# A change to a kernel

A Trainium2 kernel in raw Bass. Each change is traced through the code before it is run; then its result is given, and at the end why.

## The inputs

From the reference program:

~~~python
D_MODEL = 1024
BATCH = 1
SEQ = 512
DEPTH = 1
CHUNK = 64
GMLP_BLOCK = 128
GMLP_GROUPS = 8
GMLP_WIDTH = D_MODEL
GMLP_GROUP_WIDTH = GMLP_WIDTH // GMLP_GROUPS
HEAD_DIM = 64
N_HEADS = D_MODEL // HEAD_DIM
N_KV_HEADS = 4
WINDOW = 128
WINDOW_CHUNKS = WINDOW // CHUNK
ATTN_WIDTH = N_HEADS * HEAD_DIM
KV_WIDTH = N_KV_HEADS * HEAD_DIM
IN_SPLITS = (GMLP_WIDTH, GMLP_WIDTH, ATTN_WIDTH, KV_WIDTH, KV_WIDTH, D_MODEL, D_MODEL)
IN_WIDTH = sum(IN_SPLITS)
N_GROUPS = 4
EXPERTS_PER_GROUP = 8
N_EXPERTS = N_GROUPS * EXPERTS_PER_GROUP
TOP_K = 2
D_EXPERT = D_MODEL // 2
EPS = 1e-6
NEG_INF = -1e30
kernel_name = "hybrid_gmlp_swa_hmoe_block"
_drawn_inputs = setup_inputs
def setup_inputs(seed: int = 0) -> dict:
    key = jax.random.key(seed)
    ks = jax.random.split(key, 24)
    f32 = jnp.float32
    L = DEPTH
    def nrm(k, shape, scale):
        return jax.random.normal(k, shape, f32) * scale
    return {
        "x": nrm(ks[0], (BATCH, SEQ, D_MODEL), 1.0),
        "norm_mix_g": 1.0 + nrm(ks[1], (L, D_MODEL), 0.02),
        "w_in": nrm(ks[2], (L, D_MODEL, IN_WIDTH), D_MODEL ** -0.5),
        "gate_bias": nrm(ks[3], (L, 2 * D_MODEL), 0.1),
        "gmlp_ln_g": 1.0 + nrm(ks[4], (L, GMLP_WIDTH), 0.02),
        "gmlp_ln_b": nrm(ks[5], (L, GMLP_WIDTH), 0.02),
        "gmlp_w_s": nrm(ks[6], (L, GMLP_GROUPS, GMLP_BLOCK, GMLP_BLOCK), 0.5 * GMLP_BLOCK ** -0.5),
        "gmlp_b_s": 1.0 + nrm(ks[7], (L, GMLP_GROUPS, GMLP_BLOCK), 0.1),
        "attn_sinks": nrm(ks[8], (L, N_HEADS), 0.5),
        "w_branch_a": nrm(ks[9], (L, GMLP_WIDTH, D_MODEL), GMLP_WIDTH ** -0.5),
        "w_branch_b": nrm(ks[10], (L, ATTN_WIDTH, D_MODEL), ATTN_WIDTH ** -0.5),
        "w_out": nrm(ks[11], (L, D_MODEL, D_MODEL), D_MODEL ** -0.5),
        "norm_ffn_g": 1.0 + nrm(ks[12], (L, D_MODEL), 0.02),
        "w_router_group": nrm(ks[13], (L, D_MODEL, N_GROUPS), D_MODEL ** -0.5),
        "b_router_group": nrm(ks[14], (L, N_GROUPS), 0.01),
        "w_router_expert": nrm(ks[15], (L, D_MODEL, N_EXPERTS), D_MODEL ** -0.5),
        "b_router_expert": nrm(ks[16], (L, N_EXPERTS), 0.01),
        "w_gate": nrm(ks[17], (L, N_EXPERTS, D_MODEL, D_EXPERT), D_MODEL ** -0.5),
        "w_up": nrm(ks[18], (L, N_EXPERTS, D_MODEL, D_EXPERT), D_MODEL ** -0.5),
        "w_down": nrm(ks[19], (L, N_EXPERTS, D_EXPERT, D_MODEL), D_EXPERT ** -0.5),
        "norm_final_g": 1.0 + nrm(ks[20], (D_MODEL,), 0.02),
    }
def setup_inputs(seed=0):
    import zlib
    import numpy as np
    out = dict(_drawn_inputs(seed))
    spreads = {}
    factors = {'gmlp_ln_g': 3.913,
     'gmlp_ln_b': 4.912,
     'attn_sinks': 3.509,
     'b_router_group': 4.166,
     'b_router_expert': 3.314,
     'norm_final_g': 2.95}
    for name, (base, spread) in spreads.items():
        noise = np.random.default_rng([zlib.crc32(name.encode()), seed]).standard_normal(out[name].shape)
        drawn = base * np.exp(spread * noise) if base else spread * noise
        out[name] = __import__('jax').numpy.asarray(drawn.astype(out[name].dtype))
    for name, factor in factors.items():
        out[name] = (out[name] * factor).astype(out[name].dtype)
    return out
~~~

## The kernel

This version passes the check below. Parts that the changes do not touch are left out, as marked.

~~~python
from collections import namedtuple
from contextlib import ExitStack
import numpy as np
import concourse.bass as bass
from concourse import mybir
F32 = mybir.dt.float32
F32R = mybir.dt.float32r
BF16 = mybir.dt.bfloat16
I32 = mybir.dt.int32
ALU = mybir.AluOpType
ACT = mybir.ActivationFunctionType
AX = mybir.AxisListType
P = 128
# ... lines 14 to 17 left out
def build_block(nc, x, norm_mix_g, w_in, gate_bias, gmlp_ln_g, gmlp_ln_b, gmlp_w_s, gmlp_b_s,
# ... lines 19 to 22 left out
    TT = SEQ // P
    KT = D // P
# ... lines 25 to 27 left out
    HD = D // H
# ... lines 29 to 31 left out
    NG = w_router_group.shape[2]
    NE = w_router_expert.shape[2]
    EPG = NE // NG
    DE = w_gate.shape[3]
# ... lines 36 to 40 left out
    NR = NG + NE
# ... lines 42 to 63 left out
    def at(name, shape, dt, kb):
        return nc.alloc_sbuf_tensor_at(name, shape, dt, offset=base + int(kb * KB))
# ... lines 66 to 84 left out
    mgT_hi = at("mgT_hi", [P, KT, SEQ], F32R, 96)
    mgT_lo = at("mgT_lo", [P, KT, SEQ], F32R, 112)
    raw = [at(f"raw{b}", [P, 2048], F32, 128 + 8 * b) for b in range(2)]
    whi = [at(f"whi{b}", [P, 2048], F32R, 144 + 8 * b) for b in range(2)]
    wlo = [at(f"wlo{b}", [P, 2048], F32R, 160 + 8 * b) for b in range(2)]
    kT = [at(f"kT{side}", [P, 2, SEQ], F32, 176 + 4 * side) for side in range(2)]
    probs = [at(f"probs{b}", [P, REP, P], F32, 184 + 2 * b) for b in range(2)]
    va_even = at("va_even", [P, TT, KVW], F32, 188)
    probsT = [at(f"probsT{b}", [P, REP, P], F32, 192 + 2 * b) for b in range(2)]
    merged = at("merged", [P, SEQ], F32, 202)
    wsT = at("wsT", [P, GROUPS, P], F32, 198)
    alibi = at("alibi", [P, 2 * REP, P], F32, 202)
    va_odd = at("va_odd", [P, TT - 1, KVW], F32, 206)
    gbuf = [at(f"gbuf{b}", [P, SEQ], F32, 214 + 2 * b) for b in range(2)]
    vec_rows = at("vec_rows", [5 * KT, P], F32, 214)
    ident = at("ident", [P, P], F32, 218)
    small = at("small", [P, 220], F32, 218.5)
    R = [at(f"R{u}", [P, 8 * DE], F32, kb) for u, kb in enumerate((0, 32, 48, 64, 16, 80, 144, 160))]
    first_gate = at("first_gate", [P, 8 * DE], F32, 8)
    gate_rest = at("gate_rest", [P, 2 * DE], F32, 200)
    first_down = [at(f"first_down{half}", [P, 4 * DE], F32, kb) for half, kb in enumerate((24, 136))]
    hn_hi = at("hn_hi", [P, TT, KT, P], F32R, 96)
    hn_lo = at("hn_lo", [P, TT, KT, P], F32R, 112)
    hg = at("hg", [P, TT, KT, P], F32, 128)
    hgT = [at(f"hgT{j}", [P, KT, 2 * P], F32, 144 + 8 * j) for j in range(2)]
    packT = at("packT", [P, KT, 2 * P], F32, 128)
    y_hi = at("y_hi", [P, D], F32R, 136)
    y_lo = at("y_lo", [P, D], F32R, 140)
    h_tok = at("h_tok", [P, TT, D], F32, 176)
# ... lines 114 to 119 stand in the diff
    onehotT = [at(f"onehotT{b}", [P, SEQ], F32R, kb) for b, kb in enumerate((196, 206))]
    silu_g = at("silu_g", [P, DE], F32, 200)
    actT = at("actT", [P, FT, P], F32, 200)
    act_rows = at("act_rows", [P, FT, P], F32, 202)
    sort_cmp = at("sort_cmp", [P, SORTED, SORTED], F32, 192)
    order_cmp = at("order_cmp", [1, SORTED, SORTED], F32, 192)
    weight_b = at("weight_b", [P, 2 * P], F32, 205)
    row_iota = at("row_iota", [P, 2 * P], F32, 213)
    weight_a = at("weight_a", [P, TT, 2 * P], F32, 214)
    final_g = at("final_g", [P, D], F32, 208)
    result = at("result", [P, TT, D], F32, 32)
    square_of = at("square_of", [P, 8, 512], F32, 0)
    taken = [0]
    def col(n):
        taken[0] += n
        assert taken[0] <= 220
        return small[:, taken[0] - n:taken[0]]
    mix_g, gate_b, ffn_gT, final_gT, sinks = col(KT), col(2 * KT), col(KT), col(KT), col(2 * REP)
    mean_sq, rstd, root_work = col(TT), col(TT), col(TT)
    ln_stats, ln_mv = col(TT * 12), col(TT * 2)
    neg_max, sink_e, denom = ([col(REP) for _ in range(2)] for _ in range(3))
    eps_col, x_root = col(1), col(TT)
    w_first, w_second, row_both = col(TT), col(TT), col(2 * TT)
    row_first, row_second = row_both[:, 0:TT], row_both[:, TT:2 * TT]
    row_weight = [col(1) for _ in range(2)]
    half_sq = ln_stats[:, 0:2 * TT]
    room = [208.0]
    def temp(name, shape, dt=F32):
        n = int(np.prod(shape[1:])) * (2 if dt == BF16 else 4) / KB
# ... lines 149 to 151 left out
    em, rank, beyond = (temp(f"route{i}", [P, TT, NE]) for i in range(3))
# ... lines 153 to 162 left out
    earlier = at("earlier", [P, P], BF16, 199)
# ... lines 164 to 173 left out
    with ctx:
        bank = [ctx.enter_context(nc.psum_tensor(f"bank{i}", [P, 512], F32)) for i in range(8)]
        def sem(name):
            return ctx.enter_context(nc.semaphore(name))
# ... lines 178 to 222 left out
        landed = []
        for c in range(UNITS):
            landed.append((landed[c - 2] if c >= 2 else 0) + 16 * len(units[c]))
        x_loaded, x_reloaded = [sem(f"x_loaded{t}") for t in range(TT)], sem("x_reloaded")
        vecs_loaded = sem("vecs_loaded")
        consts_loaded, late_loaded = sem("consts_loaded"), sem("late_loaded")
        unit_loaded = [sem("unit_loaded0"), sem("unit_loaded1")]
        hi_split, lo_split = sem("hi_split"), sem("lo_split")
        half_used = sem("half_used")
        ident_made, iota_made, route_iotas_made = sem("ident_made"), sem("iota_made"), sem("route_iotas_made")
        vecs_psum = sem("vecs_psum")
        square_summed, vecs_ready = sem("square_summed"), sem("vecs_ready")
        eps_made, x_root_ready, x_normed, first_lo = (sem(n) for n in ("eps_made", "x_root_ready", "x_normed", "first_lo"))
        xnT_psum, xhi_ready, xnT_ready = (sem(n) for n in ("xnT_psum", "xhi_ready", "xnT_ready"))
        act_tile_done, act_tile_read = sem("act_tile_done"), sem("act_tile_read")
        dve_tile_done, gate_used = sem("dve_tile_done"), sem("gate_used")
        wsT_psum, wsT_ready, ln_ready = sem("wsT_psum"), sem("wsT_ready"), sem("ln_ready")
        va_psum, va_ready, kT_cleared = sem("va_psum"), sem("va_ready"), sem("kT_cleared")
        sv_done, sp_ready = sem("sv_done"), sem("sp_ready")
        alibi_ready, scores_done, scores_read, negmax_ready = (
            sem(n) for n in ("alibi_ready", "scores_done", "scores_read", "negmax_ready"))
        exp_done, probs_ready, turned, probsT_ready = (
            sem(n) for n in ("exp_done", "probs_ready", "turned", "probsT_ready"))
        pv_done, att_ready, merged_ready, h_ready = (
            sem(n) for n in ("pv_done", "att_ready", "merged_ready", "h_ready"))
        dve_step = sem("dve_step")
        hsq_summed, hg_ready, hgT_psum, hgT_a, hgT_b, rstd_ready = (
            sem(n) for n in ("hsq_summed", "hg_ready", "hgT_psum", "hgT_a", "hgT_b", "rstd_ready"))
# ... lines 251 to 256 stand in the diff
        over_slot_loaded = [sem(f"over_slot_loaded{s}") for s in range(4)]
        over_pair_free = sem("over_pair_free")
        Line = namedtuple("Line", "row_step onehot_ready pack_done pack_a pack_b gate_done up_done silu_ready rows_ready "
                          "rows_turned actT_ready y_left down_done y_hi_ready y_lo_ready weights_turned "
                          "row_weight_ready onehotT_ready spread_done h_added")
        main = Line(*(sem(name) for name in Line._fields))
        over = Line(*(sem("over_" + name) for name in Line._fields))
        ysq_summed, y_gained, out_stored = sem("ysq_summed"), sem("y_gained"), sem("out_stored")
        final_g_psum, final_g_ready = sem("final_g_psum"), sem("final_g_ready")
        y_mean_ready, y_root_ready = sem("y_mean_ready"), sem("y_root_ready")
        y_rstd_ready, last_spread = sem("y_rstd_ready"), sem("last_spread")
        result_low, result_high = sem("result_low"), sem("result_high")
        ranks_read, first_onehot, first_weights = sem("ranks_read"), sem("first_onehot"), sem("first_weights")
        ordered, spare_loaded = sem("ordered"), sem("spare_loaded")
        gate_half_done, up_half_done, down_half_done = (sem(f"{name}_half_done") for name in ("gate", "up", "down"))
        last_loaded = [sem(f"last_loaded{c}") for c in range(4)]
        def wait_unit_used(eng, c):
            if c < Q:
                if c % 2 == 0:
                    eng.wait_ge(half_used, c // 2 + 1)
                else:
                    eng.wait_ge(act_tile_done, 4 * (c // 2 + 1))
            elif c < GA:
                eng.wait_ge(act_tile_done, 8 + 2 * (c - Q + 1))
            elif c < WO:
                if (c - GA) % 2 == 0:
                    eng.wait_ge(act_tile_done, 28 + (c - GA) + 2)
                else:
# ... lines 285 to 311 left out
        def _(sp):
# ... lines 313 to 320 left out
            def load_half(k, s, w, e, half):
                part = slice(half * 4 * DE, (half + 1) * 4 * DE)
                sp.dma_start(R[2 * (k % 4) + s][:, part].rearrange("p (a n) -> p a n", a=1),
                             w[0, bass.ds(e, 1), :, :].rearrange("a (p c) n -> p a (c n)", p=P)[:, :, part]
# ... lines 325 to 342 left out
            for c in range(2, UNITS - 2):
                load_unit(c)
                if c == GB + 3:
                    sp.wait_ge(att_ready, STEPS)
                    sp.dma_start(h_tok[:, :, :], x[0].rearrange("(t p) d -> p t d", p=P)).then_inc(x_reloaded, 16)
                    for dst, src in ((ffn_g[:, :], norm_ffn_g[0].partition_broadcast(P)),
                                     (w_router[:, :, 0:NG], w_router_group[0].rearrange("(c p) n -> p c n", p=P)),
                                     (w_router[:, :, NG:NR], w_router_expert[0].rearrange("(c p) n -> p c n", p=P)),
                                     (b_router[:, 0:NG], b_router_group[0].partition_broadcast(P)),
                                     (b_router[:, NG:NR], b_router_expert[0].partition_broadcast(P))):
# ... lines 353 to 368 left out
            sp.wait_ge(logits_done, TT)
# ... lines 370 to 387 left out
            for i in range(1, ITERS):
# ... lines 389 to 397 left out
                for m, w in enumerate((w_gate, w_up, w_down)):
                    if i == 1 and m == 0:
                        continue
                    for a in range(n_e // 2):
# ... lines 402 to 430 left out
                        for part, (c0, c1, n0, n1) in enumerate(LAST_PARTS):
                            for s in range(4):
                                sp.dma_start(R[2 * (LAST_STEPS[s // 2] % 4) + s % 2][:, :]
# ... lines 434 to 436 left out
                                             ).then_inc(last_loaded[part], 16)
# ... lines 438 to 443 left out
        def _(pool):
            pool.memset(ident[:, :], 0.0).then_inc(ident_made, 1)
            pool.wait_ge(ident_made, 1)
            pool.affine_select(out=ident[:, :], in_=ident[:, :], compare_op=ALU.not_equal, fill=1.0, base=0,
# ... lines 448 to 472 left out
        def _(pe):
            pe.wait_ge(ident_made, 2)
            pe.wait_ge(vecs_loaded, 16 * 4)
            pe.transpose(bank[0][:, 0:5 * KT], vec_rows[:, :], ident[0:5 * KT, 0:5 * KT]).then_inc(vecs_psum, 1)
            for t in range(TT):
                pe.wait_ge(x_normed, t + 1)
                for k in range(WIDE):
                    mm = pe.transpose(bank[4 + k][:, t * P:(t + 1) * P], xn_tok[:, t, k * P:(k + 1) * P], ident[:, :])
# ... lines 481 to 486 left out
            def wide_unit(c, kh, xT_hi, xT_lo, done, before_last=None):
# ... lines 488 to 490 left out
                for t in range(TT):
# ... lines 492 to 497 left out
                    for k in range(WIDE):
# ... lines 499 to 505 left out
                        ts = slice(t * P, (t + 1) * P)
# ... lines 507 to 515 left out
            def first_unit():
# ... lines 517 to 519 left out
                for k in range(WIDE):
# ... lines 521 to 525 left out
                    for t in range(TT):
                        ts = slice(t * P, (t + 1) * P)
# ... lines 528 to 532 left out
                    for t in range(TT):
                        mm = pe.transpose(bank[4 + k][:, t * P:(t + 1) * P], xn_tok[:, t, (WIDE + k) * P:(WIDE + k + 1) * P],
                                          ident[:, :])
                    mm.then_inc(xnT_psum, 1)
            def tall_tile(c, m, dst, xT_hi, xT_lo, done):
# ... lines 538 to 541 left out
                ms = slice(m * P, (m + 1) * P)
# ... lines 543 to 549 left out
            def attention_slot(s):
# ... lines 551 to 565 left out
                if 3 <= s < STEPS + 3:
# ... lines 567 to 569 left out
                    keys = slice(0, P if n else HD)
# ... lines 571 to 576 left out
                if 2 <= s < STEPS + 2:
                    _, n = step_of(s - 2)
                    keys = slice(0 if n else HD, P)
# ... lines 580 to 582 left out
                    for r in range(REP):
                        mm = pe.transpose(bank[5 + s % 2][0:P if n else HD, r * P:(r + 1) * P], probs[s % 2][:, r, keys], ident[:, :])
                    mm.then_inc(turned, 1)
            for c in range(ZV, Q):
# ... lines 587 to 590 left out
                if c == 1:
                    pe.wait_ge(consts_loaded, 16 * 6)
                    for g in range(GROUPS):
                        mm = pe.transpose(bank[6 + g // 4][:, (g % 4) * P:(g % 4 + 1) * P], ws_nat[:, g, :], ident[:, :])
# ... lines 595 to 598 left out
            for c in range(ZU, GA):
                for m in range(2):
                    g = 2 * (c - ZU) + m
                    act_tile(c, m, 20 + g)
                    if g == 0:
                        pe.wait_ge(wsT_ready, 1)
                        pe.wait_ge(act_tile_read, 20)
                        for j in range(2):
                            for t in range(TT):
                                mm = pe.transpose(bank[6 + j][:, t * P:(t + 1) * P], vaT[:, j, t * P:(t + 1) * P], ident[:, :])
                        mm.then_inc(va_psum, 1)
                        for j in range(2):
                            for t in range(TT - 1):
                                mm = pe.transpose(bank[4 + j][:, t * P:(t + 1) * P],
                                                  vaT[:, j, t * P + HD:(t + 1) * P + HD], ident[:, :])
# ... lines 614 to 628 left out
                        pe.wait_ge(sp_ready, KT)
                    d = 2 * u + m
                    pe.wait_ge(gate_used, 8 + d)
                    tall_tile(GA + 2 * u + 1, m, bank[2][:, :], spT_hi, spT_lo, dve_tile_done)
                    attention_slot(5 + 4 * u + m)
            for u in range(4):
                for m in range(2):
                    act_tile(GB + 2 * u, m, 36 + 2 * u + m)
                for m in range(2):
                    if u == 0 and m == 0:
                        pe.wait_ge(att_ready, STEPS)
                    d = 8 + 2 * u + m
                    pe.wait_ge(gate_used, 8 + d - 1)
                    tall_tile(GB + 2 * u + 1, m, bank[2 + d % 2][:, :], attT_hi, attT_lo, dve_tile_done)
            pe.wait_ge(act_tile_read, 44)
            pe.wait_ge(merged_ready, KT - 1)
            def turn_h(t):
                pe.wait_ge(h_ready, TT + t + 1)
                if t >= 2:
                    pe.wait_ge(hgT_a, t - 1)
                    pe.wait_ge(hgT_b, t - 1)
                for c in range(KT):
                    mm = pe.transpose(bank[4 + 2 * (t % 2) + c // 4][:, (c % 4) * P:(c % 4 + 1) * P],
                                      h_tok[:, t, c * P:(c + 1) * P], ident[:, :])
                mm.then_inc(hgT_psum, 1)
            def route(t):
                pe.wait_ge(hgT_a, t + 1)
                if t < TT - 1:
                    pe.wait_ge(hgT_b, t + 1)
# ... lines 658 to 665 stand in the diff
                    turn_h(t)
            for c in range(WO, UNITS):
# ... lines 668 to 678 stand in the diff
            keep_warm(5)
            pe.wait_ge(route_iotas_made, 10)
            pe.wait_ge(picked_ready, 1)
            pe.wait_ge(h_ready, 2 * TT)
            for t in range(TT):
                dst = bank[5][:, t * NE:(t + 1) * NE]
                pe.matmul(dst, all_ones[:, :], spaced_row[:, :], start=True, stop=False)
                for tp in range(t + 1):
                    mm = pe.matmul(dst, earlier[:, :] if tp == t else all_ones[:, :],
                                   picked[:, tp, :], start=False, stop=(tp == t))
            mm.then_inc(ranks_done, 1)
            for t in range(TT):
                mm = pe.matmul(bank[6][:, 0:NE], all_ones[:, :], picked[:, t, :], start=(t == 0), stop=(t == TT - 1))
            mm.then_inc(ranks_done, 1)
            def gather_first():
                def add_part(part, t, c):
                    last = part is hn_lo and t == TT - 1
                    mm = pe.matmul(bank[PACK_BANKS[c // 2]][:, (c % 2) * 2 * P:(c % 2 + 1) * 2 * P],
                                   part[:, t, c, :], onehot[:, t, :], start=(part is hn_hi and t == 0 and c % 2 == 0),
                                   stop=last, skip_group_check=True)
                    if last and c % 2 == 1:
                        mm.then_inc(main.pack_done, 1)
                def add_high(t):
                    pe.wait_ge(first_onehot, t + 1)
                    pe.wait_ge(hn_hi_ready, t + 1)
                    for c in range(KT):
                        add_part(hn_hi, t, c)
                def add_low(t):
# ... lines 707 to 716 stand in the diff
                    for t in (2, 3):
                        add_part(hn_lo, t, c)
            def gather_rows(line, g):
                pe.wait_ge(line.onehot_ready, g)
                for c in range(KT):
                    for t in range(TT):
                        for part in (hn_hi, hn_lo):
                            mm = pe.matmul(bank[PACK_BANKS[c // 2]][:, (c % 2) * 2 * P:(c % 2 + 1) * 2 * P],
                                           part[:, t, c, :], onehot[:, t, :],
                                           start=(t == 0 and part is hn_hi), stop=(t == TT - 1 and part is hn_lo))
                    if c % 2 == 1:
                        mm.then_inc(line.pack_done, 1)
            def project(line, slots, odd, dst, done, packed=None, half_done=None, part_of=None):
                for slot, loaded in slots:
                    pe.wait_ge((slot_loaded if line is main else over_slot_loaded)[slot], loaded)
                n_e = 2 * len(slots)
                w = P // n_e
                for c in range(KT):
                    if packed is not None and c % 2 == 0:
                        pe.wait_ge(line.pack_b if c // 2 % 2 else line.pack_a, packed + c // 4)
                    for s in range(n_e):
                        mm = pe.matmul(dst[s * w:(s + 1) * w, :], packT[:, c, odd * P + s * w:odd * P + (s + 1) * w],
                                       part_of(s, c) if part_of else R[2 * slots[s // 2][0] + s % 2][:, c * DE:(c + 1) * DE],
                                       start=(c == 0), stop=(c == KT - 1))
                    if half_done is not None and c == KT // 2 - 1:
                        mm.then_inc(half_done, 1)
                mm.then_inc(done, 1)
            def first_gate_part(s, c):
# ... lines 745 to 747 left out
            def turn_weights(line, odd):
                for t in range(TT):
                    mm = pe.transpose(bank[7][:, t * P:(t + 1) * P], weight_a[:, t, odd * P:(odd + 1) * P], ident[:, :])
                mm.then_inc(line.weights_turned, 1)
            def turn_rows(line, i):
                pe.wait_ge(line.rows_ready, i + 1)
                for c in range(FT):
                    mm = pe.transpose(bank[4][:, c * P:(c + 1) * P], act_rows[:, c, :], ident[:, :])
# ... lines 756 to 786 left out
            def project_last_down(slots, part):
                pe.wait_ge(last_loaded[part], 64)
                w = P // 4
                c0, c1, n0, n1 = LAST_PARTS[part]
# ... lines 791 to 809 left out
            def start_final(j):
                n, t, b = FINAL[j]
                pe.matmul(bank[b][:, :], ident[:, :], h_tok[:, t, n * 512:(n + 1) * 512], start=True, stop=False)
# ... lines 813 to 819 left out
            def fill(n, b=3):
                pe.matmul(bank[b][:, 0:n], ident[:, :], h_tok[:, 0, 0:n], start=True, stop=True)
# ... lines 822 to 875 left out
            for k in range(KT):
                mm = pe.matmul(bank[1 if k < 4 else 4][:, (k % 4) * P:(k % 4 + 1) * P],
                               final_gT[:, k:k + 1].to_broadcast([P, P]), ident[:, :], start=True, stop=True)
# ... lines 879 to 915 left out
        def _(act):
# ... lines 917 to 922 left out
            def split_hi(c):
# ... lines 924 to 926 left out
                act.activation(whi[c % 2][:, :], raw[c % 2][:, :], ACT.Copy).then_inc(hi_split, 1)
# ... lines 928 to 935 left out
            def attention_slot(s):
                if 2 <= s < STEPS + 2:
                    _, n = step_of(s - 2)
                    keys = slice(0, P if n else HD)
# ... lines 940 to 942 left out
                    act.activation(probsT[s % 2][keys, :, :], bank[5 + s % 2][keys, :].rearrange("k (r q) -> k r q", r=REP),
                                   ACT.Copy).then_inc(probsT_ready, 1)
# ... lines 945 to 964 left out
            for k in range(KT):
                act.wait_ge(xnT_psum, k + 1)
                act.activation(xnT_hi[:, k, :], bank[4 + k % 4][:, :], ACT.Copy, scale=mix_g[:, k:k + 1]).then_inc(xhi_ready, 1)
# ... lines 968 to 977 left out
            for c in range(Q, ZU):
                start_unit(c)
                for m in range(2):
# ... lines 981 to 984 left out
                    if 8 <= j < 10:
                        act.activation(kT[0][0:HD, j - 8, :], bank[j % 2][0:HD, :], ACT.Copy)
                        act.activation(kT[1][HD:P, j - 8, :], bank[j % 2][HD:P, :], ACT.Copy).then_inc(act_tile_read, 1)
                    else:
                        dst = qT[:, j, :] if j < 8 else vaT[:, j - 10, :]
                        act.activation(dst, bank[j % 2][:, :], ACT.Copy).then_inc(act_tile_read, 1)
# ... lines 991 to 1007 left out
                start_unit(GB + 2 * u)
                for m in range(2):
                    j = 2 * u + m
                    gate_tile(36 + j, ACT.Tanh, bias=gate_b[:, KT + j:KT + j + 1], scale=0.5)
                start_unit(GB + 2 * u + 1)
            for c in range(WO, UNITS):
                start_unit(c)
            def square_h(n, t):
                act.wait_ge(h_ready, TT * n + t + 1)
                if n or t:
                    act.wait_ge(hsq_summed, TT * n + t)
                act.activation(squares[:, :], h_tok[:, t, n * 512:(n + 1) * 512], ACT.Square, scale=float(D) ** -0.5,
                               accum_out=half_sq[:, TT * n + t:TT * n + t + 1]).then_inc(hsq_summed, 1)
            def copy_hgT(t, half):
                act.wait_ge(hgT_psum, t + 1)
                act.activation(hgT[t // 2][:, 4 * half:4 * half + 4, (t % 2) * P:(t % 2 + 1) * P],
                               bank[4 + 2 * (t % 2) + half][:, :].rearrange("p (c q) -> p c q", c=4),
                               ACT.Copy).then_inc(hgT_c if half else hgT_a, 1)
            for t in range(TT):
                square_h(0, t)
            square_h(1, 0)
            square_h(1, 1)
            def scale_h(t):
                act.wait_ge(rstd_ready, t // 2 + 1)
                act.wait_ge(hg_ready, TT + t + 1)
                act.activation(hn_hi[:, t, :, :], hg[:, t, :, :], ACT.Copy, scale=rstd[:, t:t + 1]).then_inc(hn_hi_ready, 1)
            copy_hgT(0, 0)
            copy_hgT(1, 0)
            square_h(1, 2)
# ... lines 1037 to 1045 stand in the diff
            act.activation(gexp[:, :, :], gexp[:, :, :], ACT.Exp).then_inc(route_exp, 1)
            act.wait_ge(route_sub, 2)
            act.activation(r4[5], r4[5], ACT.Exp).then_inc(route_exp, 1)
            def copy_pack(line, g):
                for c in (0, 4):
                    act.wait_ge(line.pack_done, 4 * g + c // 2 + 1)
                    act.activation(packT[:, c:c + 2, :], bank[PACK_BANKS[c // 2]][:, :].rearrange("p (c q) -> p c q", c=2),
                                   ACT.Copy).then_inc(line.pack_a, 1)
            def expert_pair(line, i, odd):
                act.wait_ge(line.gate_done, i + 1)
                act.activation(silu_g[:, :], bank[0][:, :], ACT.Silu).then_inc(line.silu_ready, 1)
                turn_and_scale(line, i, odd)
            def copy_actT(line, i):
                act.wait_ge(line.rows_turned, i + 1)
                act.activation(actT[:, :, :], bank[4][:, :].rearrange("p (c q) -> p c q", c=FT),
                               ACT.Copy).then_inc(line.actT_ready, 1)
            def high_y(line, i, odd, n):
                act.wait_ge((line.y_left, line.down_done)[n], i + 1)
                act.activation(y_hi[:, n * 512:(n + 1) * 512], bank[5 + n][:, :], ACT.Copy,
                               scale=row_weight[odd]).then_inc(line.y_hi_ready, 1)
            def turn_and_scale(line, i, odd):
                copy_actT(line, i)
                act.wait_ge(line.row_weight_ready, i + 1)
                for n in range(2):
                    high_y(line, i, odd, n)
            act.wait_ge(h_ready, 8)
            copy_pack(main, 0)
            for i in range(LAST):
                if i == OVER_AT:
# ... lines 1075 to 1087 left out
            for n in range(2):
                act.activation(final_g[:, n * 512:(n + 1) * 512], bank[1 + 3 * n][:, :], ACT.Copy).then_inc(final_g_ready, 1)
# ... lines 1090 to 1098 left out
            def root_y(pair):
                part = slice(2 * pair, 2 * pair + 2)
                act.wait_ge(y_mean_ready, pair + 1)
                act.activation(x_root[:, part], mean_sq[:, part], ACT.Sqrt).then_inc(y_root_ready, 1)
            def scale_y(j):
                n, t, b = FINAL[j]
                half = result[:, t, n * 512:(n + 1) * 512]
                act.activation(half, half, ACT.Copy, scale=rstd[:, t:t + 1]).then_inc(result_high, 1)
# ... lines 1107 to 1120 left out
        def _(dve):
# ... lines 1122 to 1145 left out
            def make_alibi():
# ... lines 1147 to 1151 left out
                for h in range(H):
                    pair, side, r = h // (2 * REP), h // REP % 2, h % REP
                    half = slice(side * HD, (side + 1) * HD)
                    last = dve.tensor_scalar(alibi[half, pair * REP + r, :], dist[half, :], -slopes[h], None, ALU.mult)
# ... lines 1156 to 1214 left out
            for pair in range(2):
                part = slice(2 * pair, 2 * pair + 2)
                y, value, work = rstd[:, part], mean_sq[:, part], root_work[:, part]
                dve.wait_ge(x_root_ready, pair + 1)
                dve.tensor_scalar(value, value, EPS, None, ALU.add)
                then(dve.reciprocal(y, x_root[:, part]))
# ... lines 1221 to 1225 left out
            def first_low(k):
                cols = slice(k * 512, (k + 1) * 512)
# ... lines 1228 to 1308 left out
                    dve.scalar_tensor_tensor(out=merged[:, :], in0=gbuf[j % 2][:, :], scalar=1.0, in1=bank[2 + j % 2][:, :],
                                             op0=ALU.add, op1=ALU.mult).then_inc(gate_used, 1)
                    dve.wait_ge(gate_used, 16 + j + 1)
                    then(dve.tensor_tensor(merged[:, :], merged[:, :], branch_a[:, j, :], ALU.add))
                    then(dve.tensor_scalar(mgT_hi[:, j, :], merged[:, :], 0.5, None, ALU.mult))
                    dve.scalar_tensor_tensor(out=mgT_lo[:, j, :], in0=merged[:, :], scalar=0.5,
                                             in1=mgT_hi[:, j, :].bitcast(F32), op0=ALU.mult,
                                             op1=ALU.subtract).then_inc(merged_ready, 1)
            def add_h(n, t):
                dve.wait_ge(dve_tile_done, 16 + 4 * n + t + 1)
                part = h_tok[:, t, n * 512:(n + 1) * 512]
                dve.tensor_tensor(part, bank[t][:, :], part, ALU.add).then_inc(h_ready, 1)
            def gain_h(n, t):
                half = slice(n * 512, (n + 1) * 512)
                dve.wait_ge(h_ready, TT * n + t + 1)
                dve.tensor_tensor(hg[:, t, :, n * 64:(n + 1) * 64].rearrange("q c p -> q p c"),
                                  h_tok[:, t, half].rearrange("q (p c) -> q p c", c=KT),
                                  ffn_g[:, half].rearrange("q (p c) -> q p c", c=KT), ALU.mult).then_inc(hg_ready, 1)
            def copy_hgT(t):
                dve.wait_ge(hgT_psum, t + 1)
                dve.tensor_copy(hgT[t // 2][:, 4:8, (t % 2) * P:(t % 2 + 1) * P],
                                bank[5 + 2 * (t % 2)][:, :].rearrange("p (c q) -> p c q", c=4)).then_inc(hgT_b, 1)
            start_unit(WO)
            start_unit(WO + 1)
            dve.wait_ge(x_reloaded, 16)
            for t in range(TT):
                add_h(0, t)
            start_unit(WO + 2)
            dve.wait_ge(lo_split, UNITS)
            dve.wait_ge(late_loaded, 16 * 5)
            dve.tensor_tensor(w_router[:, :, :], w_router[:, :, :], ffn_gT.unsqueeze(2).to_broadcast([P, KT, NR]),
                              ALU.mult).then_inc(router_scaled, 1)
            for t in range(TT):
                gain_h(0, t)
            def norm_h(pair):
                part = slice(2 * pair, 2 * pair + 2)
                dve.wait_ge(hsq_summed, TT + 2 * pair + 2)
                then(dve.tensor_tensor(mean_sq[:, part], half_sq[:, part],
                                       half_sq[:, TT + 2 * pair:TT + 2 * pair + 2], ALU.add))
                inverse_root(rstd[:, part], mean_sq[:, part])
                dve.memset(root_work, 0.0).then_inc(rstd_ready, 1)
            add_h(1, 0)
            gain_h(1, 0)
            add_h(1, 1)
            gain_h(1, 1)
            norm_h(0)
            add_h(1, 2)
            copy_hgT(0)
            copy_hgT(1)
            gain_h(1, 2)
            add_h(1, 3)
            gain_h(1, 3)
            copy_hgT(2)
            norm_h(1)
            def low_h(t):
                dve.wait_ge(hn_hi_ready, t + 1)
# ... lines 1365 to 1372 stand in the diff
                return a[:, 0:n].unsqueeze(1).to_broadcast([P, TT, n])
            dve.wait_ge(late_loaded, 16 * 5)
            for t in range(TT):
                dve.wait_ge(logits_done, t + 1)
                dve.scalar_tensor_tensor(out=logits[:, t, :], in0=bank[t][:, 0:NR], scalar=rstd[:, t:t + 1], in1=b_router[:, :],
                                         op0=ALU.mult, op1=ALU.add).then_inc(logits_ready, 1)
            dve.wait_ge(logits_ready, TT)
            dve.wait_ge(route_iotas_made, 10)
            glog, elog = logits[:, :, 0:NG], logits[:, :, NG:NR]
            gmax, best, p_group, v1, v2, gap = r4[:6]
            sel_a, sel_b = sel[:, 0, :, :], sel[:, 1, :, :]
            work = cand[:, 0, :, :]
            def first_of(values, top, chosen, work, n, op=ALU.is_equal):
                then(dve.tensor_tensor(work, values, wide_t(top, n), ALU.is_equal))
                then(dve.scalar_tensor_tensor(out=work, in0=work, scalar=-64.0, in1=wide_e(expert_iota, n),
                                              op0=ALU.mult, op1=ALU.add))
                then(dve.tensor_reduce(best, work, AX.X, ALU.min))
                then(dve.tensor_tensor(chosen, work, wide_t(best, n), op))
            then(dve.tensor_reduce(gmax, glog, AX.X, ALU.max))
            dve.tensor_tensor(gexp[:, :, :], glog, wide_t(gmax, NG), ALU.subtract).then_inc(route_sub, 1)
            first_of(glog, gmax, gcand[:, :, :], gcand[:, :, :], NG, ALU.is_gt)
            then(dve.scalar_tensor_tensor(out=em[:, :, :].rearrange("p t (g e) -> p t g e", g=NG),
                                          in0=gcand[:, :, :].unsqueeze(3).to_broadcast([P, TT, NG, EPG]), scalar=MASKED,
                                          in1=elog.rearrange("p t (g e) -> p t g e", g=NG), op0=ALU.mult, op1=ALU.add))
            in_group, work_8, first_8, second_8 = (rank[:, :, k * EPG:(k + 1) * EPG] for k in range(4))
            both_8 = beyond[:, :, 0:EPG]
            then(dve.tensor_reduce(in_group, em[:, :, :].rearrange("p t (g e) -> p t e g", g=NG), AX.X, ALU.max))
            then(dve.tensor_reduce(v1, in_group, AX.X, ALU.max))
            first_of(in_group, v1, first_8, work_8, EPG)
# ... lines 1402 to 1412 left out
            in_all_groups(sel_a, first_8).then_inc(choices_spread, 1)
            in_all_groups(sel_b, second_8).then_inc(choices_spread, 1)
            rows_of = row_both.rearrange("p (k t) -> p k t", k=2)
            def pick_rows(values):
                then(dve.tensor_tensor(cand[:, :, :, :], sel[:, :, :, :],
                                       values.unsqueeze(1).to_broadcast([P, 2, TT, NE]), ALU.mult))
                then(dve.tensor_reduce(rows_of, cand[:, :, :, :], AX.X, ALU.add))
            def pick_rows_of(values, t0, t1):
                then(dve.tensor_tensor(cand[:, :, t0:t1, :], sel[:, :, t0:t1, :],
                                       values[:, t0:t1, :].unsqueeze(1).to_broadcast([P, 2, t1 - t0, NE]), ALU.mult))
                then(dve.tensor_reduce(rows_of[:, :, t0:t1], cand[:, :, t0:t1, :], AX.X, ALU.add))
            dve.wait_ge(choices_spread, 2)
            dve.wait_ge(ranks_done, 1)
            ranks = bank[5][:, 0:TT * NE].rearrange("p (t e) -> p t e", t=TT)
            def first_rows(t):
                dve.tensor_scalar(onehot[:, t, :], spaced_iota[:, :], row_first[:, t:t + 1], None,
                                  ALU.is_equal).then_inc(main.row_step, 1)
            def second_rows(t):
                dve.wait_ge(main.row_step, t + 1)
                dve.scalar_tensor_tensor(out=onehot[:, t, :], in0=spaced_iota[:, :], scalar=row_second[:, t:t + 1],
                                         in1=onehot[:, t, :].bitcast(F32), op0=ALU.is_equal,
                                         op1=ALU.add).then_inc(first_onehot, 1)
            pick_rows_of(ranks, 0, 1)
            first_rows(0)
            second_rows(0)
            pick_rows_of(ranks, 1, TT)
            first_rows(1)
            first_rows(2)
            second_rows(1)
# ... lines 1442 to 1448 stand in the diff
                dve.tensor_scalar(v1, gap, 1.0, None, ALU.add)
                then(dve.tensor_reduce(p_group, gexp[:, :, :], AX.X, ALU.add))
                then(dve.tensor_tensor(v1, v1, p_group, ALU.mult))
                then(dve.reciprocal(w_first, v1))
                then(dve.tensor_tensor(w_second, gap, w_first, ALU.mult))
                make_weights(main, spaced_iota, 4)
                dve.memset(root_work, 0.0).then_inc(first_weights, 1)
                then(dve.tensor_copy(rank[:, :, :], ranks))
                dve.wait_ge(ranks_done, 2)
                dve.tensor_copy(count[:, :], bank[6][:, 0:NE]).then_inc(ranks_read, 1)
                dve.wait_ge(ranks_read, 1)
            def make_weights(line, numbers, made):
                for t in range(TT):
                    dve.tensor_scalar(weight_a[:, t, :], numbers[:, :], row_first[:, t:t + 1], w_first[:, t:t + 1],
                                      ALU.is_equal, ALU.mult).then_inc(line.row_step, 1)
                    if t:
                        dve.wait_ge(line.row_step, made + 3 * t)
                    dve.tensor_scalar(weight_b[:, :], numbers[:, :], row_second[:, t:t + 1], w_second[:, t:t + 1],
                                      ALU.is_equal, ALU.mult).then_inc(line.row_step, 1)
                    dve.wait_ge(line.row_step, made + 3 * t + 2)
                    dve.tensor_tensor(weight_a[:, t, :], weight_a[:, t, :], weight_b[:, :], ALU.add).then_inc(line.row_step, 1)
                dve.wait_ge(line.row_step, made + 12)
            def make_onehot(line, g, made):
                make_weights(line, row_iota, made)
                dve.tensor_scalar(onehot[:, :, :], weight_a[:, :, :], 0.0, None, ALU.is_gt).then_inc(line.onehot_ready, 1)
                dve.tensor_scalar(row_both, row_both, -2.0 * P, None, ALU.add).then_inc(line.row_step, 1)
                dve.wait_ge(line.row_step, made + 13)
            def copy_pack(line, g):
                for c in (2, 6):
# ... lines 1478 to 1480 left out
            def sort_experts():
                rest = slice(FIXED, NE)
# ... lines 1483 to 1494 left out
            def final_rows():
                rest = slice(FIXED, NE)
# ... lines 1497 to 1556 left out
            def add_rows(line, i):
                for n in range(2):
                    for t in range(TT):
                        dve.wait_ge(line.spread_done, 8 * i + TT * n + t + 1)
                        part = h_tok[:, t, n * 512:(n + 1) * 512]
                        dve.tensor_tensor(part, bank[SPREAD_BANKS[n][t]][:, :], part, ALU.add).then_inc(line.h_added, 1)
# ... lines 1563 to 1616 left out
            def final_mean(pair):
                part = slice(2 * pair, 2 * pair + 2)
                dve.wait_ge(ysq_summed, 6 + 2 * pair)
                dve.scalar_tensor_tensor(out=mean_sq[:, part], in0=half_sq[:, part], scalar=EPS,
                                         in1=half_sq[:, TT + 2 * pair:TT + 2 * pair + 2], op0=ALU.add,
                                         op1=ALU.add).then_inc(y_mean_ready, 1)
            def final_rstd(pair):
                part = slice(2 * pair, 2 * pair + 2)
                y, value, work = rstd[:, part], mean_sq[:, part], root_work[:, part]
                dve.wait_ge(y_root_ready, pair + 1)
                then(dve.reciprocal(y, x_root[:, part]))
# ... lines 1628 to 1668 left out
~~~

## The check

Each version is built for the chip and then run in the instruction-level simulator with its race detector on. The run must end, and the outputs must be finite and agree with the reference within bounds. A version can fail by a data race, a semaphore race, a deadlock, NaN or inf, wrong values, a read of memory that it has not written, or a refusal by the build. The simulator fills memory that was never written with NaN and refuses most reads of bytes that still belong to an earlier tile.

## Change 1, to the kernel above

~~~diff
--- before.py
+++ after.py
@@ -114,6 +114,7 @@
     ffn_g = at("ffn_g", [P, D], F32, 192)
     w_router = at("w_router", [P, KT, NR], F32, 196)
     squares = at("squares", [P, 512], F32, 216)
+    logitsT = at("logitsT", [P, TT, P], F32, 214)
     logits = at("logits", [P, TT, NR], F32, 198)
     b_router = at("b_router", [P, NR], F32, 198.5625)
     onehot = at("onehot", [P, TT, 2 * P], F32R, 192)
@@ -251,6 +252,7 @@
         hn_hi_ready, hn_lo_ready = sem("hn_hi_ready"), sem("hn_lo_ready")
         router_scaled, logits_done, hgT_c = sem("router_scaled"), sem("logits_done"), sem("hgT_c")
         logits_ready = sem("logits_ready")
+        logitsT_done, logitsT_copied = sem("logitsT_done"), sem("logitsT_copied")
         route_sub, route_exp, picked_ready, choices_spread, ranks_done, routed = (
             sem(n) for n in ("route_sub", "route_exp", "picked_ready", "choices_spread", "ranks_done", "routed"))
         slot_loaded = [sem(f"slot_loaded{s}") for s in range(4)]
@@ -658,8 +660,14 @@
                 else:
                     pe.wait_ge(hgT_c, 1)
                 for c in range(KT):
-                    mm = pe.matmul(bank[t][:, 0:NR], hgT[t // 2][:, c, (t % 2) * P:(t % 2 + 1) * P],
-                                   w_router[:, c, :], start=(c == 0), stop=(c == KT - 1))
+                    mm = pe.matmul(bank[t][c % 2 * 64:c % 2 * 64 + NR, P:2 * P], w_router[:, c, :],
+                                   hgT[t // 2][:, c, (t % 2) * P:(t % 2 + 1) * P], start=(c < 2), stop=(c >= KT - 2))
+                mm.then_inc(logitsT_done, 1)
+            def turn_logits(t):
+                pe.wait_ge(logitsT_copied, 2 * t + 2)
+                for half in range(2):
+                    part = slice(half * 64, half * 64 + NR)
+                    mm = pe.matmul(bank[t][:, 0:NR], logitsT[part, t, :], ident[part, part], start=(half == 0), stop=(half == 1))
                 mm.then_inc(logits_done, 1)
             def turn_first_tiles():
                 for t in range(2):
@@ -668,11 +676,15 @@
                 wide_unit(c, c % 2, mgT_hi, mgT_lo, dve_tile_done, turn_first_tiles if c == UNITS - 1 else None)
             pe.wait_ge(router_scaled, 1)
             route(0)
+            route(1)
             turn_h(2)
-            route(1)
             turn_h(3)
             route(2)
+            turn_logits(0)
+            turn_logits(1)
             route(3)
+            turn_logits(2)
+            turn_logits(3)
             def keep_warm(n):
                 for _ in range(n):
                     pe.matmul(bank[4][:, :], ident[:, :], h_tok[:, 0, 0:512], start=True, stop=True)
@@ -707,10 +719,9 @@
                     pe.wait_ge(hn_lo_ready, t + 1)
                     for c in range(KT):
                         add_part(hn_lo, t, c)
-                add_high(0)
+                for t in range(TT):
+                    add_high(t)
                 add_low(0)
-                for t in range(1, TT):
-                    add_high(t)
                 add_low(1)
                 pe.wait_ge(hn_lo_ready, TT)
                 for c in range(KT):
@@ -1037,9 +1048,18 @@
             scale_h(0)
             scale_h(1)
             square_h(1, 3)
+            def copy_logitsT(t):
+                act.wait_ge(logitsT_done, t + 1)
+                for half in range(2):
+                    part = slice(half * 64, half * 64 + NR)
+                    act.activation(logitsT[part, t, :], bank[t][part, P:2 * P], ACT.Copy).then_inc(logitsT_copied, 1)
+            copy_logitsT(0)
             copy_hgT(2, 0)
+            copy_logitsT(1)
             copy_hgT(3, 0)
             copy_hgT(3, 1)
+            copy_logitsT(2)
+            copy_logitsT(3)
             scale_h(2)
             scale_h(3)
             act.wait_ge(route_sub, 1)
@@ -1365,8 +1385,6 @@
                 dve.scalar_tensor_tensor(out=hn_lo[:, t, :, :], in0=hg[:, t, :, :], scalar=rstd[:, t:t + 1],
                                          in1=hn_hi[:, t, :, :].bitcast(F32), op0=ALU.mult,
                                          op1=ALU.subtract).then_inc(hn_lo_ready, 1)
-            low_h(0)
-            low_h(1)
             def wide_t(a, n):
                 return a.unsqueeze(2).to_broadcast([P, TT, n])
             def wide_e(a, n=NE):
@@ -1442,7 +1460,7 @@
             first_rows(3)
             second_rows(2)
             second_rows(3)
-            for t in range(2, TT):
+            for t in range(TT):
                 low_h(t)
             def first_group_weights():
                 dve.wait_ge(route_exp, 2)
~~~

### Trace

1. The diff, hunk by hunk.
 - `logitsT` is added: [P, TT, P] F32 at 214 KiB, 2 KiB per partition, so 214 to 216.
 - Semaphores `logitsT_done` and `logitsT_copied` are added.
 - `route(t)` now writes a transposed product into `bank[t]` rows 0:36 and 64:100, columns 128:256. `turn_logits(t)` transposes and adds the halves into `bank[t][:, 0:36]`.
 - The PE order becomes route 0, route 1, turn_h 2, turn_h 3, route 2, turn_logits 0 and 1, route 3, turn_logits 2 and 3.
 - `gather_first` issues all `add_high` before `add_low(0)`.
 - ACT gains four `copy_logitsT(t)`, two copies each.
 - DVE drops the early `low_h(0)` and `low_h(1)`; the later loop covers t = 0..3.

2. Does `logitsT` overlap live bytes? `gbuf[0]` (214 to 216) is last read by DVE at j = 6. The first ACT write waits for `logitsT_done` 1, which follows `turn_h(0)`'s wait `h_ready` 5, and those adds follow the merged tiles on DVE. `squares` begins at 216, `row_iota` ends at 214. `weight_a` (214 to 218) is written only after DVE has waited `logits_ready` 4, hence `logits_done` 4, hence the last PE read. The overlaps close on those waits.

3. Shapes in `route`. NR = 4 + 32 = 36. The stationary `w_router[:, c, :]` is [128, 36], the moving operand [128, 128], the output 36 rows by 128 columns. Even c writes rows 0:36 and odd c rows 64:100. `start=(c < 2)`: c = 0 clears bits in quadrants 0 and 1, c = 1 in quadrants 2 and 3. The Trainium skill's PSUM page says groups in different quadrants of one bank are independent, and that different column tiles may use one bank together. c = 6 and 7 carry `stop`. The accumulation is right.

4. Is `bank[t]` free when `route(t)` writes? It held the wide unit's output, read by `add_h(1, t)`. `turn_h(t)` waits `h_ready >= TT + t + 1`, and `route(t)` waits `hgT_a >= t + 1`, which follows it: 5 for t = 0, 7 for t = 2, 8 for t = 3. That closes it.

5. Deadlock, walked by hand. Route 0 and route 1 need `hgT_a` 2 and `hgT_b` 2, from ACT's first copies and DVE's `copy_hgT(0)`, `copy_hgT(1)`; neither depends on new work. ACT reaches `copy_logitsT(0)` after `square_h(1,3)`, which needs `h_ready` 8, supplied by DVE `add_h(1,3)` without new waits. Turn 2 and turn 3 need `hgT_a` and `hgT_b` up to 2. Route 2 needs `hgT_a` 3 (ACT, after `copy_logitsT(0)`) and `hgT_b` 3. Turn_logits 0 and 1 need `logitsT_copied` 2 and 4, and `copy_logitsT(1)` waits only for `logitsT_done` 2, already raised. Route 3 needs `hgT_a` 4 and `hgT_c` 1, both issued on ACT before `copy_logitsT(2)`. Turns 2 and 3 need 6 and 8. No cycle appears.

6. Semaphore counts. Only ACT raises `logitsT_copied`, twice per tile, so 2t + 2 means both halves. `logitsT_done` is raised once per tile on the last matmul, c = 7; MATMULs complete in program order. `logits_done` still totals 4, as DVE and SP expect.

7. Does deferring `low_h` break readers? PE's highs wait `first_onehot` up to 4, all issued on DVE before the `low_h` loop, and `hn_hi_ready`. `add_low(0)` then waits `hn_lo_ready` 1. `packT` (128 to 136) overwrites `hg` tiles 0 and 1 only after the corresponding `pack_done`, which needs the last low part. Loads into 136 to 144 are gated in lines left out; the printed count of `hn_lo_ready` still ends at 4, in the same tile order. `rstd` is read by the logits operation without the removed wait on `hn_hi_ready`. Tiles 2 and 3 never had that wait in front of them, so their order had to come from `norm_h`'s own steps, whose inner lines are left out; pair 0 runs the same function.

8. ACT reads `bank[t][part, P:2P]` after `logitsT_done`, while PE works in another bank. `turn_logits(t)` writes `bank[t]` after both copies. `keep_warm` writes bank 4 after route 2 and route 3 waited for the copies out of it. No two-engine bank conflict is seen. `ident[part, part]` is a 36 by 36 identity on the same partitions as `logitsT[part]`, and the values sum to the former logits, apart from rounding.

9. The two matmuls of `turn_logits`: `pe.matmul(bank[t][:, 0:NR], logitsT[part, t, :], ident[part, part], start=(half == 0), stop=(half == 1))`. Half 0 contracts partitions 0:36, half 1 partitions 64:100. The operands' start partition picks the row tile, so these are row tiles 0 and 64. Both outputs are `bank[t]`, partitions 0 to 127, columns 0 to 35: the same bank and all the same quadrants. Does anything separate them? They are adjacent in the loop, and the only wait, `logitsT_copied`, precedes both. No semaphore stands between.

10. Does PE queue order suffice? For one row tile, writes land in issue order. The Trainium skill's PSUM page makes an exception: different row tiles may not access one PSUM bank at the same time, software must synchronise them, and two such writes to one bank and quadrant raise a collision at four or more fp32 columns. Here there are 36 columns. The tensor engine page describes matmuls of different row groups running concurrently, starting a few nanoseconds apart. The pair therefore has the forbidden form, four times over. The printed attention copies keep `kT[0]` and `kT[1]` as half-filled tensors with a `kT_cleared` semaphore, consistent with avoiding partial-row contractions there.

11. Weighing. Placement, counts, progress and arithmetic close. The one remaining fault is the unsynchronised pair of row tiles into one bank, met first at `turn_logits(0)`. Whether the race detector models collisions inside the tensor engine is not shown, so a pass remains quite possible; if it fails, a PSUM bank conflict is the expected form.

Verdict before the run: it fails with a data race (chance of passing: 46 in 100).

### Result

The version failed with a data race.

~~~text
PsumBankConflict: PSUM bank conflict (core 0): PE WRITE(bank0) and the earlier PE WRITE(bank0) both use PSUM bank 0, partitions 0-31, and nothing orders them: the earlier instruction is PE instruction #2000 and engine PE is only synchronized with PE instructions through #1983. PSUM collision: two Tensor Engine matmuls from different row tiles (stationary operands at SBUF partitions 0 and 64, tiling mode 64x128) write the same PSUM bank quadrant (partitions 0-127 and 0-127) without ordering. The PE array runs different row tiles of one tiling mode concurrently; on trn2 this is NRT error 1004 (PSUM_COLLISION) at 4 or more fp32 columns per matmul and silently wrong sums at 1-2 columns.
Prior Instruction I-3390 :  PE Matmult wait:S[logitsT_copied]>=2 out=[dt.float32@bank0_set:[[512, 128], [1, 36]]] in=[dt.float32@ident_90_set:[[128, 36], [1, 36]], dt.float32@logitsT_116_set:[[512, 36], [1, 128]]] start_tensor_calc=True stop_tensor_calc=False tile_size=(64, 128) tile_position=(0, 0) 
Current Instruction I-3391 :  PE Matmult out=[dt.float32@bank0_set:[[512, 128], [1, 36]]] in=[dt.float32@ident_90_set+8256:[[128, 36], [1, 36]], dt.float32@logitsT_116_set+32768:[[512, 36], [1, 128]]] start_tensor_calc=False stop_tensor_calc=True tile_size=(64, 128) tile_position=(64, 0)  update:S[logits_done]++1
~~~

## Trying a fix

Steps 9 and 10 found this fault. Instructions I-3390 and I-3391 are the two halves of `turn_logits(0)`, from SBUF partitions 0 and 64 into `bank[0]`. The wait `logitsT_copied` precedes both, so the second half needs a wait on the first's completion.

~~~diff
--- before.py
+++ after.py
@@ -254,4 +254,5 @@
         logits_ready = sem("logits_ready")
         logitsT_done, logitsT_copied = sem("logitsT_done"), sem("logitsT_copied")
+        half_turned = sem("half_turned")
         route_sub, route_exp, picked_ready, choices_spread, ranks_done, routed = (
             sem(n) for n in ("route_sub", "route_exp", "picked_ready", "choices_spread", "ranks_done", "routed"))
@@ -669,4 +670,7 @@
                     part = slice(half * 64, half * 64 + NR)
                     mm = pe.matmul(bank[t][:, 0:NR], logitsT[part, t, :], ident[part, part], start=(half == 0), stop=(half == 1))
+                    if half == 0:
+                        mm.then_inc(half_turned, 1)
+                        pe.wait_ge(half_turned, t + 1)
                 mm.then_inc(logits_done, 1)
             def turn_first_tiles():
~~~

The first half of each tile raises a semaphore of its own, and PE waits for `t + 1` before the second. The calls run in tile order 0 to 3, so the count matches, and the increment precedes its wait, so no deadlock arises. `logits_done` still totals 4. The risks are one more semaphore in an unprinted total and a later fault that the first one hid, such as the deferred `low_h` against left-out loads. Chance of passing: 86 in 100.

The patched version passed the check.

The pass confirms that a completion wait between the two halves removes the conflict and that no later fault was hidden in this check; the patched version was not run on a chip. The patch cures the fault: both accumulating matmuls remain, and the second starts only after the first has completed. It gives up the overlap of the two row tiles and keeps the rest of the change. No other printed place needs the mend.

## Why change 1 failed

The deciding rule comes from the Trainium skill's PSUM page: matmuls from different row tiles may not write one bank and quadrant at the same time, and software must order them. Program order alone does not. Before the change, the logits came from matmuls in `route` that each contracted all 128 partitions, so no second row tile wrote their banks. The hazard is real on a chip: the page measured error 1004 for such pairs at four or more fp32 columns.

The trace in hindsight. The trace's forecast was right, and by the real cause: step 9 found the pair and step 10 the rule.

Step 7 rested on left-out lines for the loads into 136 to 144 and for `norm_h`'s inner steps. Step 10's reading of `kT_cleared` as avoiding partial-row contractions was a guess. The result settles step 11's doubt: the detector does model row-tile collisions inside the tensor engine. The patched version keeps the two-column-tile writes of `route`, which step 3 cleared, and the deferred `low_h`, and it passed.

To carry over. When matmuls of one tiling mode lie in different row tiles because their operands start at different partitions, such as 0 and 64, check whether they write the same PSUM bank and quadrant, accumulating or not, with no completion wait or drain between them: TensorE queue order does not separate row tiles of one tiling mode.
